# A change to a kernel

A Trainium2 kernel in Tile. Each change is traced through the code before it is run; then its result is given, and at the end why.

## The inputs

From the reference program:

~~~python
D_MODEL = 1024
BATCH = 1
SEQ = 512
DEPTH = 1
CHUNK = 64
Q_BLOCK = 128
DA_HEADS = 4
DA_HEAD_DIM = 64
DA_WIDTH = DA_HEADS * 2 * DA_HEAD_DIM
SB_HEADS = 8
SB_HEAD_DIM = 64
SB_WIDTH = SB_HEADS * SB_HEAD_DIM
MIX_WIDTH = DA_WIDTH + SB_WIDTH
IN_WIDTH = 3 * DA_WIDTH + 3 * SB_WIDTH
REL_BUCKETS = 32
REL_MAX_DIST = 128
N_GROUPS = 4
EXPERTS_PER_GROUP = 8
N_EXPERTS = N_GROUPS * EXPERTS_PER_GROUP
TOP_K = 2
EXPERT_HIDDEN = 512
MOE_BLOCK = 256
EPS = 1e-6
CTX_LEN = 256
GRID_W = 64
FOURIER_GROUPS = 4
FOURIER_GROUP_DIM = 128
FOURIER_WIDTH = FOURIER_GROUPS * FOURIER_GROUP_DIM
MLA_HEADS = 8
QK_NOPE_DIM = 64
QK_ROPE_DIM = 32
V_HEAD_DIM = 64
Q_LORA_RANK = 256
KV_LORA_RANK = 128
MIX_WIDTH_2 = FOURIER_WIDTH + MLA_HEADS * V_HEAD_DIM
KV_COL = FOURIER_WIDTH + Q_LORA_RANK
IN_WIDTH_2 = FOURIER_WIDTH + Q_LORA_RANK + KV_LORA_RANK + QK_ROPE_DIM
D_FF = -(-8 * D_MODEL // (3 * 256)) * 256
ROPE_BASE = 10000.0
NORM_EPS = 1e-6
_drawn_inputs = setup_inputs
def setup_inputs(seed=0):
    out = dict(first_inputs(seed))
    for name, value in second_inputs(seed + 1).items():
        if name != "x":
            out[name + "_2"] = value
    return out
def setup_inputs(seed=0):
    import zlib
    import numpy as np
    out = dict(_drawn_inputs(seed))
    spreads = {}
    factors = {'qn_g': 2.677,
     'kn_g': 3.153,
     'lam_q1': 62.068,
     'sb_out_g': 2.824,
     'b_router_g': 53.608,
     'b_router_e': 6.544,
     'ctx_2': 3.155,
     'g_q_a_2': 8.0,
     'g_kv_a_2': 2.978,
     'lam_k2': 2.77,
     'subln_g': 4.071,
     'g_ffn': 2.86,
     'b_ada_2': 3.83,
     'g_post_mix_2': 4.877,
     'g_pre_ffn_2': 3.261,
     'g_post_ffn_2': 4.54}
    for name, (base, spread) in spreads.items():
        noise = np.random.default_rng([zlib.crc32(name.encode()), seed]).standard_normal(out[name].shape)
        drawn = base * np.exp(spread * noise) if base else spread * noise
        out[name] = __import__('jax').numpy.asarray(drawn.astype(out[name].dtype))
    for name, factor in factors.items():
        out[name] = (out[name] * factor).astype(out[name].dtype)
    return out
~~~

## The kernel

This version passes the check below. Parts that the changes do not touch are left out, as marked.

~~~python
import contextlib
import math
import numpy as np
import concourse.bass as bass
from concourse import mybir
F32 = mybir.dt.float32
F32R = mybir.dt.float32r
BF16 = mybir.dt.bfloat16
I32 = mybir.dt.int32
AF = mybir.ActivationFunctionType
ALU = mybir.AluOpType
AX = mybir.AxisListType
PSUM = bass.MemoryType.PSUM
DRAM = bass.MemoryType.DRAM
P = 128
S = 512
D = 1024
NT = S // P
KD = D // P
EPS = 1e-6
NEG = -1e30
def constants():
    c = {}
    q = np.arange(P)
    c["sq"] = np.concatenate([
        np.eye(P),
        np.where(q[None, :] < q[:, None], 0.0, NEG),
        q[:, None] < q[None, :],
        q[:, None] % 32 == np.arange(2)[None, :],
    ], axis=1).astype(np.float32)
    tok = np.arange(S)
    f = np.float32(10000.0) ** (-np.arange(8, dtype=np.float32) / np.float32(8))
    ang = np.stack([(tok // 64)[:, None].astype(np.float32) * f, (tok % 64)[:, None].astype(np.float32) * f], 1)
    rope = np.stack([np.cos(ang), np.sin(ang)], 1)
    c["rope"] = np.ascontiguousarray(rope.reshape(NT, P, 32).transpose(1, 0, 2)).astype(np.float32)
    a = 2 * np.pi / S * (np.outer(np.arange(S), np.arange(256)) % S)
    dft = np.stack([np.cos(a), np.sin(a)], 1)
    c["dft_t"] = np.ascontiguousarray(dft.reshape(NT, P, 2 * 256).transpose(1, 0, 2)).astype(np.float32)
    a = 2 * np.pi / P * (np.outer(q, q) % P)
    c["alt"] = np.stack([1.0 - 2.0 * (q % 2), 0.0 * q], 1).astype(np.float32)
    c["dft_c"] = (np.concatenate([np.cos(a), np.sin(a)], 1) / 256).astype(np.float32)
    c["iota"] = np.arange(S, dtype=np.float32)[None, :]
    c["tok1"] = (q[:, None] + P * np.arange(NT)[None, :] + 1).astype(np.float32)
    rel = np.arange(640) - 127 - 384
    n = np.abs(rel)
    nf = np.maximum(n, 1).astype(np.float32)
    large = 8 + (np.log(nf / np.float32(8)) / np.float32(math.log(128 / 8)) * np.float32(8)).astype(np.int32)
    large = np.minimum(large, 15)
    bucket = np.where(rel > 0, 16, 0) + np.where(n < 8, n, large)
    oh = np.zeros((32, 640), np.float32)
    oh[bucket, np.arange(640)] = 1.0
    c["onehot"] = oh
    return c
_INS = ['x', 'g_attn', 'w_in', 'qn_g', 'kn_g', 'lam_q1', 'lam_k1', 'lam_q2', 'lam_k2', 'subln_g',
        'sb_out_g', 'rel_bias', 'w_o', 'g_ffn', 'w_router_g', 'b_router_g', 'w_router_e', 'b_router_e',
        'w1', 'w3', 'w2', 'c_2', 'ctx_2', 'c_ctx_2', 'w_ada_2', 'b_ada_2', 'g_pre_mix_2', 'g_post_mix_2',
        'g_pre_ffn_2', 'g_post_ffn_2', 'w_in_2', 'g_q_a_2', 'w_q_b_2', 'g_kv_a_2', 'w_kv_b_2',
        'w_fourier_2', 'w_out_2', 'w_gate_2', 'w_up_2', 'w_down_2']
NW = 3
NW2 = 2
class K:
    def __init__(self, tc, I, out, upto=9):
        self.tc, self.nc, self.I, self.out = tc, tc.nc, I, out
        self.n = 0
        self.upto = upto
        with (
            tc.tile_pool(name="const", bufs=1) as cp,
            tc.tile_pool(name="keep", bufs=1) as kp,
            tc.tile_pool(name="wst", bufs=NW) as wp,
            tc.tile_pool(name="wsp", bufs=3) as sp,
            tc.tile_pool(name="sm", bufs=4) as sm,
            tc.tile_pool(name="dram", bufs=1, space=DRAM) as dp,
        ):
            self.cp, self.kp, self.wp, self.sp, self.sm, self.dp = cp, kp, wp, sp, sm, dp
            with self.banks(), tc.tile_pool(name="p1", bufs=1) as p1:
                self.setup()
                self.phase1(p1)
            if upto >= 2:
                with (self.banks(), tc.tile_pool(name="p2", bufs=1) as p2,
                      tc.tile_pool(name="wst2", bufs=NW2) as self.wp2):
# ... lines 81 to 87 left out
    def banks(self):
        tc = self.tc
        with (
            tc.tile_pool(name=self.name("acc"), bufs=4, space=PSUM) as self.pa,
            tc.tile_pool(name=self.name("ps"), bufs=3, space=PSUM) as self.pq,
            tc.tile_pool(name=self.name("po"), bufs=1, space=PSUM) as self.po,
        ):
            yield
    def name(self, s):
        self.n += 1
        return f"{s}_{self.n}"
    def psum(self):
        t = self.pq.tile([P, 512], F32, tag="ps", name=self.name("ps"))
        return t
    def accum(self):
        t = self.pa.tile([P, 512], F32, tag="acc", name=self.name("acc"))
        return t
    def half(self, i):
        return tuple(self.kp.tile([P, 4, S], F32R, tag=f"{b}{i}", name=self.name(f"{b}{i}")) for b in ("hi", "lo"))
    def both(self):
        return self.picker([self.half(0), self.half(1)])
    @staticmethod
    def picker(hs):
        return lambda k, s=slice(None): tuple(b[:, k % 4, s] for b in hs[k // 4])
    def big2(self):
        self.ring += 1
        p = self.wp if self.ring % (NW + NW2) < NW else self.wp2
        return p.tile([P, 4096], F32, tag="w", name=self.name("w"))
    def big(self):
        return self.wp.tile([P, 4096], F32, tag="w", name=self.name("w"))
    def chunk(self, src, new=None):
        w = (new or self.big)()
        k, n = src.shape[1], src.shape[2]
        v = w[:, :k * n].rearrange("p (k n) -> p k n", k=k)
        self.nc.sync.dma_start(v, src)
        return v
    def split(self, src):
        nc = self.nc
        m, n = src.shape
        hi = self.sp.tile([P, 512], F32R, tag="whi", name=self.name("whi"))[:m, :n]
        lo = self.sp.tile([P, 512], F32R, tag="wlo", name=self.name("wlo"))[:m, :n]
        nc.scalar.activation(hi, src, AF.Copy)
        nc.vector.tensor_tensor(lo, src, hi.bitcast(F32), ALU.subtract)
        return hi, lo
    def mm3(self, out, a, b, first, last):
        mm = self.nc.tensor.matmul
        mm(out, a[0], b[0], start=first, stop=False)
        mm(out, a[0], b[1], start=False, stop=False)
        mm(out, a[1], b[0], start=False, stop=last)
    def rsqrt(self, ss, scale, n):
        v = self.nc.vector
        m = self.sm.tile([P, 16], F32, tag="rs_m", name=self.name("rs_m"))[:, :n]
        y = self.sm.tile([P, 16], F32, tag="rs_y", name=self.name("rs_y"))[:, :n]
        t = self.sm.tile([P, 16], F32, tag="rs_t", name=self.name("rs_t"))[:, :n]
        v.tensor_scalar(m, ss, scale, EPS, ALU.mult, ALU.add)
        v.tensor_scalar(t.bitcast(I32), m.bitcast(I32), 1, None, ALU.logical_shift_right)
        v.tensor_scalar(y.bitcast(I32), t.bitcast(I32), -1.0, 1597463007.0, ALU.mult, ALU.add)
        v.tensor_scalar(m, m, -0.5, None, ALU.mult)
        for _ in range(3):
            v.tensor_tensor(t, y, y, ALU.mult)
            v.tensor_tensor(t, t, m, ALU.mult)
            v.scalar_tensor_tensor(y, t, 1.5, y, ALU.add, ALU.mult)
        return y
    def setup(self):
        nc, I, cp = self.nc, self.I, self.cp
        self.x = self.kp.tile([P, NT, D], F32, name="x_sb")
        for t in range(NT):
            nc.sync.dma_start(self.x[:, t, :], I["x"][0, t * P:(t + 1) * P, :])
        self.tmp = self.big()
        csq = self.tmp[:, D:D + 3 * P + 2]
        nc.scalar.dma_start(csq, I["sq"])
        self.ident = cp.tile([P, P], F32, name="ident")
        nc.vector.tensor_copy(self.ident, csq[:, :P])
        cb = cp.tile([P, 4 * P], BF16, name="cb")
        nc.vector.tensor_copy(cb[:, :3 * P], csq[:, :3 * P])
        self.sel = cp.tile([P, 2], F32, name="sel")
        nc.vector.tensor_copy(self.sel, csq[:, 3 * P:])
        nc.vector.memset(cb[:, 3 * P:], 1.0)
        self.identb, self.sbmask, self.tri, self.ones = (cb[:, i * P:(i + 1) * P] for i in range(4))
        rows = cp.tile([P, P], F32, name="rows")
        nc.gpsimd.memset(rows, 0.0)
        self.col = {}
        r = 0
        for nm, k in (("g_attn", 8), ("g_ffn", 8), ("g_pre_mix_2", 8), ("g_pre_ffn_2", 8), ("b_ada_2", 48),
                      ("g_q_a_2", 2), ("g_kv_a_2", 1), ("subln_g", 1)):
            nc.scalar.dma_start(rows[r:r + k, :], I[nm].rearrange("o (k p) -> (o k) p", p=P))
            self.col[nm] = r
            r += k
        for nm in ("qn_g", "kn_g", "sb_out_g"):
            for i in range(2):
                nc.scalar.dma_start(rows[r:r + 1, 64 * i:64 * i + 64], I[nm])
            self.col[nm] = r
            r += 1
        ps = self.psum()
        nc.tensor.transpose(ps[:, :P], rows, self.ident)
        self.cols = cp.tile([P, P], F32, name="cols")
        nc.vector.tensor_copy(self.cols, ps[:, :P])
        c = self.col
        nc.vector.tensor_scalar(self.cols[:, c["qn_g"]:c["qn_g"] + 1], self.cols[:, c["qn_g"]:c["qn_g"] + 1],
                                0.125, None, ALU.mult)
        nc.vector.tensor_scalar(self.cols[:, c["subln_g"]:c["subln_g"] + 1],
                                self.cols[:, c["subln_g"]:c["subln_g"] + 1],
                                1.0 - (0.8 - 0.6), None, ALU.mult)
    def cv(self, nm, k=0):
        i = self.col[nm] + k
        return self.cols[:, i:i + 1]
    def norm_rows(self, src, sq):
        nc = self.nc
        nt = src.shape[1]
        ss = self.sm.tile([P, 16], F32, tag="ss", name=self.name("ss"))
        for t in range(nt):
            nc.scalar.activation(sq[:, :D], src[:, t, :], AF.Square, accum_out=ss[:, t:t + 1])
        return self.rsqrt(ss[:, :nt], 1.0 / D, nt)
    def to_cols(self, src, dst, gain):
        nc = self.nc
        for k in range(KD):
            ps = self.psum()
            for t in range(src.shape[1]):
                nc.tensor.transpose(ps[:, t * P:(t + 1) * P], src[:, t, k * P:(k + 1) * P], self.ident)
            self.split_to(*dst(k), ps, gain(k))
    def split_to(self, hi, lo, src, gain):
        nc = self.nc
        nc.scalar.activation(hi, src, AF.Identity, scale=gain)
        nc.vector.scalar_tensor_tensor(lo, src, gain, hi.bitcast(F32), ALU.mult, ALU.subtract)
    def phase1(self, p1):
        nc, I, tc = self.nc, self.I, self.tc
        v, sc, te, gp = nc.vector, nc.scalar, nc.tensor, nc.gpsimd
        T = lambda shape, nm, dt=F32, bufs=1: p1.tile(shape, dt, tag=nm, bufs=bufs, name=self.name(nm))
# ... lines 216 to 223 left out
        tmp = self.tmp[:, 0:]
# ... lines 225 to 229 left out
        for h in range(4):
# ... lines 231 to 237 left out
            sk = self.dp.tile([P, 640], F32, name=f"skew{h}")
# ... lines 239 to 245 left out
        for i, nm in enumerate(("lam_q1", "lam_k1", "lam_q2", "lam_k2")):
# ... lines 247 to 259 left out
        dav = [T([P, S], f"dav{t}") for t in range(NT)]
        daq = T([P, 4, S], "daq")
        dak = T([P, 4, S], "dak")
        def proj_cols(c, dst):
            w = self.chunk(win[:, :, c * 512:(c + 1) * 512])
            ac = [self.accum() for _ in range(4)]
            for k in range(KD):
                wh, wl = self.split(w[:, k, :])
                for j in range(4):
                    s = slice(j * P, (j + 1) * P)
                    self.mm3(ac[j], (wh[:, s], wl[:, s]), hx(k), k == 0, k == KD - 1)
            for j in range(4):
                v.tensor_copy(dst[j], ac[j])
        def proj_rows(c):
            w = self.chunk(win[:, :, c * 512:(c + 1) * 512])
            ac = [self.accum() for _ in range(4)]
            for k in range(KD):
                wb = self.split(w[:, k, :])
                for t in range(NT):
                    s = slice(t * P, (t + 1) * P)
                    self.mm3(ac[t], hx(k, s), wb, k == 0, k == KD - 1)
            return ac
        proj_cols(3, sbq)
        proj_cols(4, sbk)
        for t, a in enumerate(proj_rows(5)):
            v.tensor_copy(sbv[t], a)
        for c, dst, g in ((0, daq, "qn_g"), (1, dak, "kn_g")):
            for t, a in enumerate(proj_rows(c)):
                raw = dst[:, t, :]
                v.tensor_copy(raw, a)
                sq = T([P, 8, 64], "nsq", bufs=2)
                sc.activation(sq, raw, AF.Square)
                ss = self.sm.tile([P, 16], F32, tag="ss", name=self.name("ss"))[:, :8]
                v.tensor_reduce(ss, sq, AX.X, ALU.add)
                rs = self.rsqrt(ss, 1.0 / 64, 8)
                gp.tensor_tensor(sq, raw.rearrange("p (h d) -> p h d", d=64),
                                 rs[:, :, None].to_broadcast([P, 8, 64]), ALU.mult)
                ps = self.psum()
                sqf = sq.rearrange("p h d -> p (h d)")
                for h in range(4):
                    te.transpose(ps[:, h * P:(h + 1) * P], sqf[:, h * P:(h + 1) * P], self.ident)
                sc.activation(raw, ps, AF.Identity, scale=self.cv(g))
        for t, a in enumerate(proj_rows(2)):
            v.tensor_copy(dav[t], a)
        ob = [self.half(0), self.half(1)]
        ho = self.picker(ob)
        def finish(o, t, nh, base, gain):
            dh = 512 // nh
            oc = T([P, 512], "oc", bufs=2)
            sc.activation(oc, o, AF.Copy)
            sq = T([P, 512], "nsq", bufs=2)
            gp.tensor_tensor(sq, oc, oc, ALU.mult)
            ss = self.sm.tile([P, 16], F32, tag="ss", name=self.name("ss"))[:, :nh]
            v.tensor_reduce(ss, sq.rearrange("p (h d) -> p h d", h=nh), AX.X, ALU.add)
            rs = self.rsqrt(ss, 1.0 / dh, nh)
            gp.tensor_tensor(sq.rearrange("p (h d) -> p h d", h=nh), oc.rearrange("p (h d) -> p h d", h=nh),
                             rs[:, :, None].to_broadcast([P, nh, dh]), ALU.mult)
            ps = self.psum()
            for j in range(4):
                te.transpose(ps[:, j * P:(j + 1) * P], sq[:, j * P:(j + 1) * P], self.ident)
            s = slice(t * P, (t + 1) * P)
            self.split_to(ob[base][0][:, :, s], ob[base][1][:, :, s],
                          ps.rearrange("p (h q) -> p h q", h=4), gain)
        def weighted(o, w, n, vt, cols):
            ps = self.psum()
            for kt in range(n // P):
                te.transpose(ps[:, kt * P:(kt + 1) * P], w[:, kt * P:(kt + 1) * P], self.ident)
            wt = T([P, S], "wt", bufs=3)
            sc.activation(wt[:, :n], ps[:, :n], AF.Copy)
            for kt in range(n // P):
                te.matmul(o, wt[:, kt * P:(kt + 1) * P], vt[kt][:, cols], start=kt == 0, stop=kt == n // P - 1)
        qpad = [T([P, 2, P], f"qpad{i}") for i in range(2)]
        for q in qpad:
            gp.memset(q, 0.0)
        def pad(i, src, s):
            q = qpad[i % 2]
            for a in range(2):
                r = slice(64 * a, 64 * a + 64)
                v.tensor_copy(q[r, a, :], src[r, s])
            return q
        ones = T([P, 1], "ones")
        gp.memset(ones, 1.0)
        ada = self.ada(T)
        unit = 0
        for t in range(NT):
            n = (t + 1) * P
            s = slice(t * P, n)
            o = self.po.tile([P, 512], F32, tag="o", name=self.name("o"))
            for j in range(4):
                z = [self.accum() for _ in range(2)]
                qp = pad(j, sbq[j], s)
                for a in range(2):
                    te.matmul(z[a][:, :n], qp[:, a, :], sbk[j][:, :n], start=True, stop=False)
                for a in range(2):
                    te.matmul(z[a][:, s], self.identb, self.sbmask, start=False, stop=True)
                for a in range(2):
                    g = T([P, S], "g", bufs=4)
                    w = T([P, S], "w", bufs=4)
                    sc.activation(g[:, :n], z[a][:, :n], AF.Sigmoid, scale=-0.125)
                    sc.activation(w[:, :n], z[a][:, :n], AF.Sigmoid, scale=0.125)
                    v.tensor_tensor_scan(g[:, 1:n][:, ::-1], g[:, 1:n][:, ::-1], ones.to_broadcast([P, n - 1]), 1.0,
                                         ALU.mult, ALU.mult)
                    (gp if a else v).tensor_tensor(w[:, :n - 1], w[:, :n - 1], g[:, 1:n], ALU.mult)
                    h = 2 * j + a
                    hs = slice(h * 64, h * 64 + 64)
                    weighted(o[:, hs], w, n, sbv, hs)
                unit += 1
                if unit % 2 == 0 and unit > 4:
                    ada()
            finish(o, t, 8, 1, self.cv("sb_out_g"))
        for t in range(NT):
            n = (t + 1) * P
            s = slice(t * P, n)
            o = self.po.tile([P, 512], F32, tag="o", name=self.name("o"))
            for h in range(4):
                z = [self.accum() for _ in range(2)]
                qp = pad(h, daq[:, t, h * P:(h + 1) * P], slice(None))
                for a in range(2):
                    te.matmul(z[a][:, :n], qp[:, a, :], dak[:, :t + 1, h * P:(h + 1) * P], start=True, stop=True)
                pr = []
                st = self.sm.tile([P, 8], F32, tag="st", name=self.name("st"))
                for a in range(2):
                    p = T([P, S], "gw"[a], bufs=4)
                    v.tensor_tensor_reduce(p[:, :n], z[a][:, :n], bias[h][:, 384 - t * P:], 1.0, -3e38,
                                           ALU.add, ALU.max, st[:, a:a + 1])
                    pr.append(p)
# ... lines 386 to 392 left out
                v.scalar_tensor_tensor(pr[1][:, :n], pr[0][:, :n], st[:, 6:7], pr[1][:, :n], ALU.mult, ALU.subtract)
                hs = slice(h * P, h * P + P)
                weighted(o[:, hs], pr[1], n, dav, hs)
                unit += 1
                if unit % 2 == 0:
                    ada()
            finish(o, t, 4, 0, self.cv("subln_g"))
        while self.ada_c < 12:
            ada()
        self.ada_end()
        wo = I["w_o"][0].rearrange("(k p) n -> p k n", p=P)
        for nh in range(2):
            cs = slice(nh * 512, nh * 512 + 512)
            w = self.chunk(wo[:, :, cs])
            ac = [self.accum() for _ in range(4)]
            for i, k in enumerate((4, 5, 6, 7, 0, 1, 2, 3)):
                wb = self.split(w[:, k, :])
                for t in range(NT):
                    s = slice(t * P, (t + 1) * P)
                    self.mm3(ac[t], ho(k, s), wb, i == 0, i == KD - 1)
            for t in range(NT):
                v.tensor_tensor(self.x[:, t, cs], ac[t], self.x[:, t, cs], ALU.add)
        self.context(T)
    def ada(self, T):
        nc, I = self.nc, self.I
        v, sc, te, gp = nc.vector, nc.scalar, nc.tensor, nc.gpsimd
        kp = self.kp
        cc = T([P, 2, KD], "cc")
        gp.dma_start(cc[:, 0, :], I["c_2"].rearrange("o (p k) -> p (o k)", k=KD))
        gp.dma_start(cc[:, 1, :], I["c_ctx_2"].rearrange("(p k) -> p k", k=KD))
        cs = T([P, KD, 32], "cs")
        gp.memset(cs, 0.0)
        for i in range(2):
            sc.activation(cs[:, :, i], cc[:, i, :], AF.Silu)
        self.mod = kp.tile([P, 48, 2], F32, name="mod")
        self.gm = self.dp.tile([2, D], F32, name="gm")
        wa = I["w_ada_2"][0].rearrange("(p k) n -> p k n", p=P)
        self.ada_c = 0
        def step():
            c = self.ada_c
            if c < 12:
                self.ada_c += 1
                self.ada_chunk(T, cs, wa, c)
        return step
    def ada_chunk(self, T, cs, wa, c):
        nc, I = self.nc, self.I
        v, sc, te, gp = nc.vector, nc.scalar, nc.tensor, nc.gpsimd
        ba = self.cols[:, self.col["b_ada_2"]:self.col["b_ada_2"] + 48]
        w = self.chunk(wa[:, :, c * 512:(c + 1) * 512])
        ps = self.psum()
        for i in range(2):
            for j in range(4):
                k = 4 * i + j
                te.matmul(ps[32 * j:32 * j + 32, :], cs[:, k, :], w[:, k, :], start=i == 0, stop=i == 1)
        ev = T([P, S], "g", bufs=4)
        sc.activation(ev, ps, AF.Copy)
        if c in (4, 5, 10, 11):
            ps = self.psum()
            te.matmul(ps[:1, :], self.sel[:, :1], ev, start=True, stop=True)
            evr = ps[:1, :]
        ps = self.psum()
        for b in range(4):
            te.matmul(ps[:, 2 * b:2 * b + 2], ev[:, b * P:(b + 1) * P], self.sel, start=True, stop=True)
        v.tensor_tensor(self.mod[:, 4 * c:4 * c + 4, :], ps[:, :8].rearrange("p (b i) -> p b i", b=4),
                        ba[:, 4 * c:4 * c + 4, None].to_broadcast([P, 4, 2]), ALU.add)
        if c in (4, 5, 10, 11):
            g, n = (c - 4) // 6, c % 2
            gs = slice(n * 512, n * 512 + 512)
            bb = T([1, 2, S], "bb")
            gp.dma_start(bb[:, 0, :], I["b_ada_2"][:, c * 512:(c + 1) * 512])
            gp.dma_start(bb[:, 1, :], I[("g_post_mix_2", "g_post_ffn_2")[g]][:, gs])
            v.tensor_tensor(bb[:, 0, :], evr, bb[:, 0, :], ALU.add)
            v.tensor_tensor(bb[:, 0, :], bb[:, 0, :], bb[:, 1, :], ALU.mult)
            gp.dma_start(self.gm[g:g + 1, gs], bb[:, 0, :])
    def ada_end(self):
        v, kp = self.nc.vector, self.kp
        self.gain = kp.tile([P, 3, KD], F32, name="gain")
        for i, (nm, m, o) in enumerate((("g_pre_mix_2", 0, 0), ("g_pre_ffn_2", 3, 0), ("g_pre_mix_2", 0, 1))):
            g = self.cols[:, self.col[nm]:self.col[nm] + KD]
            v.scalar_tensor_tensor(self.gain[:, i, :], self.mod[:, 8 * m + 8:8 * m + 16, o], 1.0, g, ALU.add, ALU.mult)
        self.shift = [self.mod[:, 0:8, 0], self.mod[:, 24:32, 0], self.mod[:, 0:8, 1]]
    def modulated(self, src, which, dst, tmp):
        nc = self.nc
        v, sc, te, gp = nc.vector, nc.scalar, nc.tensor, nc.gpsimd
        nt = src.shape[1]
        n = nt * P
        for k in range(KD):
            ps = self.psum()
            for t in range(nt):
                te.transpose(ps[:, t * P:(t + 1) * P], src[:, t, k * P:(k + 1) * P], self.ident)
            h = tmp()
            hi, lo = dst(k)
            v.tensor_scalar(h[:, :n], ps[:, :n], self.gain[:, which, k:k + 1], self.shift[which][:, k:k + 1],
                            ALU.mult, ALU.add)
            sc.activation(hi, h[:, :n], AF.Copy)
            gp.tensor_tensor(lo, h[:, :n], hi.bitcast(F32), ALU.subtract)
    def latent(self, ps, rows, ss, gains, dst):
        nc = self.nc
        n = ps.shape[1]
        rs = self.rsqrt(ss, 1.0 / n, 1)
        nc.vector.tensor_scalar(rows, ps, rs, None, ALU.mult)
        for i, (g, d) in enumerate(zip(gains, dst)):
            tp = self.psum()
            nc.tensor.transpose(tp[:, :P], rows[:, i * P:(i + 1) * P], self.ident)
            self.split_to(*d, tp[:, :P], g)
    def sumsq(self, ps, junk, ss=None):
        if ss is None:
            ss = self.sm.tile([P, 1], F32, tag="ss1", name=self.name("ss1"))
        self.nc.scalar.activation(junk, ps, AF.Square, accum_out=ss)
        return ss
    def context(self, T):
        nc, I = self.nc, self.I
        v, sc, te, gp = nc.vector, nc.scalar, nc.tensor, nc.gpsimd
        NC = 2
        xc = self.big()
        xv = xc[:, :NC * D].rearrange("p (t d) -> p t d", t=NC)
        gp.dma_start(xv, I["ctx_2"][0].rearrange("(t p) d -> p t d", p=P))
        rs = self.norm_rows(xv, xc[:, NC * D:])
        for t in range(NC):
            v.tensor_scalar(xv[:, t, :], xv[:, t, :], rs[:, t:t + 1], None, ALU.mult)
        hb = self.wp.tile([P, 4096], F32R, tag="w", name=self.name("hc"))
        hl = hb.rearrange("p (b k s) -> p b k s", b=2, k=KD)
        dst = lambda k: (hl[:, 0, k, :], hl[:, 1, k, :])
        self.modulated(xv, 2, dst, lambda: T([P, S], "g", bufs=4))
        self.kvc = [self.kp.tile([P, NC * P], F32R, name=f"kvc{i}") for i in range(2)]
        self.krc = self.kp.tile([P, NC, 32], F32, name="krc")
        w = self.chunk(I["w_in_2"][0].rearrange("(k p) n -> p k n", p=P)[:, :, 768:])
        ac = [self.accum() for _ in range(NC)]
        for k in range(KD):
            wb = self.split(w[:, k, :])
            for t in range(NC):
                s = slice(t * P, (t + 1) * P)
                self.mm3(ac[t][:, :160], [d[:, s] for d in dst(k)], wb, k == 0, k == KD - 1)
        for t in range(NC):
            s = slice(t * P, (t + 1) * P)
            r = T([P, S], "g", bufs=4)
            ss = self.sumsq(ac[t][:, :P], r[:, P:2 * P])
            self.latent(ac[t][:, :P], r[:, :P], ss, [self.cv("g_kv_a_2")], [[b[:, s] for b in self.kvc]])
            v.tensor_copy(self.krc[:, t, :], ac[t][:, P:160])
    def phase2(self, p2):
        nc, I, tc = self.nc, self.I, self.tc
        v, sc, te, gp = nc.vector, nc.scalar, nc.tensor, nc.gpsimd
        T = lambda shape, nm, dt=F32, bufs=1: p2.tile(shape, dt, tag=nm, bufs=bufs, name=self.name(nm))
        tt, ts, stt = v.tensor_tensor, v.tensor_scalar, v.scalar_tensor_tensor
        E, CAP = 32, 64
        iota = T([P, S], "iota")
        gp.dma_start(iota, I["iota"].to_broadcast([P, S]))
        g2 = T([P, KD], "g2")
        gp.dma_start(g2, I["g_ffn"].rearrange("o (p k) -> p (o k)", k=KD))
# ... lines 542 to 545 left out
        br = T([P, 36], "br")
        gp.dma_start(br[:, :4], I["b_router_g"].to_broadcast([P, 4]))
        gp.dma_start(br[:, 4:], I["b_router_e"].to_broadcast([P, E]))
        rt = T([P, NT, 4, 9], "rt")
        tok1 = T([P, NT], "tok1")
# ... lines 551 to 575 left out
        L = T([P, NT, 36], "L")
# ... lines 577 to 585 left out
        def bc(a, n):
            return a[:, :, None].to_broadcast([P, NT, n])
        def first_max(val, n, nm):
            m = T([P, NT], nm + "m")
            v.tensor_reduce(m, val, AX.X, ALU.max)
            eq = T([P, NT, 8], "eq", bufs=2)[:, :, :n]
            tt(eq, val, bc(m, n), ALU.is_equal)
            d = desc[:, None, :n].to_broadcast([P, NT, n])
            tt(eq, eq, d, ALU.mult)
            c = T([P, NT], "fm", bufs=2)
            v.tensor_reduce(c, eq, AX.X, ALU.max)
            o = T([P, NT, 8], nm + "o")[:, :, :n]
            tt(o, d, bc(c, n), ALU.is_equal)
            return m, o
        lg = L[:, :, :4]
        gm, go = first_max(lg, 4, "g")
# ... lines 602 to 606 left out
        sel = T([P, NT, 4, 8], "sel")
# ... lines 608 to 622 left out
        A = T([P, NT, 4, 8], "A")
# ... lines 624 to 636 left out
        ps = self.psum()
# ... lines 638 to 643 left out
        NB, NX = 15, S // CAP - 1
        ps = self.psum()
# ... lines 646 to 667 left out
        def weights(i):
            if i < E // 2 and i not in load:
                load[i] = [[self.chunk(I[nm][0, 2 * i + a].rearrange("(p k) n -> p k n", p=P), self.big2) for a in range(2)]
                           for nm in ("w1", "w3", "w2")]
        for g in range(4):
            G = T([P, NT, 8 * CAP], "G", F32R)
# ... lines 674 to 701 left out
        _, (nb,) = nc.values_load_multi_w_load_instructions(tabi[:, NB:], min_val=0, max_val=NB)
        with tc.For_i(0, nb, 1) as ib:
# ... lines 704 to 719 left out
            G = T([P, NT, 8 * CAP], "G", F32R)
# ... lines 721 to 740 left out
        v, sc, te, gp = nc.vector, nc.scalar, nc.tensor, nc.gpsimd
        ne = len(w1)
        m = 64 * ne
        ac = [self.accum() for _ in range(2)]
# ... lines 745 to 753 left out
        ps = self.psum()
# ... lines 755 to 774 left out
    def phase3(self):
        tc = self.tc
        with tc.tile_pool(name="mix", bufs=1) as pm:
            self.pm = pm
            self.mix = [self.pair("mix0"), None]
            with tc.tile_pool(name="lat", bufs=1) as pl:
                with self.banks():
                    with tc.tile_pool(name="p3a", bufs=1) as p:
                        self.project2(pl, p)
                with tc.tile_pool(name="p3b", bufs=1) as p:
                    self.attend2(p)
            with self.banks(), tc.tile_pool(name="p3c", bufs=1) as p:
                self.mix_out(p)
        with self.banks(), tc.tile_pool(name="p3d", bufs=1) as p:
            self.ffn(p)
    def pair(self, tag):
        t = self.pm.tile([P, 2, 4, S], F32R, tag=tag, name=self.name(tag))
        return t[:, 0], t[:, 1]
    def normed(self):
        xn = self.big().rearrange("p (t d) -> p t d", t=NT)
        rs = self.norm_rows(self.x, xn[:, 0, :])
        for t in range(NT):
            self.nc.vector.tensor_scalar(xn[:, t, :], self.x[:, t, :], rs[:, t:t + 1], None, ALU.mult)
        return xn
    def project2(self, pl, p):
        nc, I = self.nc, self.I
        v, sc, te, gp = nc.vector, nc.scalar, nc.tensor, nc.gpsimd
        T = lambda shape, nm, dt=F32, bufs=1: p.tile(shape, dt, tag=nm, bufs=bufs, name=self.name(nm))
        K = lambda shape, nm, dt=F32: pl.tile(shape, dt, name=nm)
# ... lines 804 to 809 left out
        ac = [self.accum() for _ in range(NT)]
# ... lines 811 to 831 left out
        ac = [self.accum() for _ in range(4)]
# ... lines 833 to 841 left out
        tmp = self.big()
# ... lines 843 to 855 left out
        db = self.wp.tile([P, 4096], F32R, tag="w", name=self.name("dh"))
# ... lines 857 to 864 left out
        for g in range(4):
# ... lines 866 to 890 left out
            gp.tensor_tensor(lo, f, hi.bitcast(F32), ALU.subtract)
    def rotate(self, dst, src, t, T):
        v = self.nc.vector
        nh = src.shape[1]
        h = lambda a, i: a.rearrange("p h (a b f) -> p h a b f", a=2, b=2)[:, :, :, i, :]
        cos, sin = (self.rope[:, t, None, 2 * i:2 * i + 2, :].to_broadcast([P, nh, 2, 8]) for i in range(2))
        tm = T([P, 4, 8, 2, 8], "rot")
        m = [tm[:, i, :nh] for i in range(4)]
        for i in range(2):
            v.tensor_tensor(m[2 * i], h(src, i), cos, ALU.mult)
            v.tensor_tensor(m[2 * i + 1], h(src, 1 - i), sin, ALU.mult)
        v.tensor_tensor(h(dst, 0), m[0], m[1], ALU.subtract)
        v.tensor_tensor(h(dst, 1), m[2], m[3], ALU.add)
    def attend2(self, p):
        nc, I, tc = self.nc, self.I, self.tc
        v, sc, te, gp = nc.vector, nc.scalar, nc.tensor, nc.gpsimd
        T = lambda shape, nm, dt=F32, bufs=1: p.tile(shape, dt, tag=nm, bufs=bufs, name=self.name(nm))
        scale = 96.0 ** -0.5
# ... lines 909 to 911 left out
        with (
            tc.tile_pool(name="ps_s", bufs=2, space=PSUM) as pss,
            tc.tile_pool(name="ps_t", bufs=1, space=PSUM) as pst,
            tc.tile_pool(name="ps_o", bufs=2, space=PSUM) as pso,
        ):
            one = lambda: pso.tile([P, 512], F32, tag="o", name=self.name("o"))
            for g in range(2):
# ... lines 919 to 926 left out
                kb = self.wp.tile([P, 4096], F32R, tag="w", name=self.name("kT"))
                kT = [kb[:, :3072].rearrange("p (h s) -> p h s", h=4), T([P, 4, 768], "kT", F32R)]
                vt = T([P, 6, 4, 64], "vt")
                rows = lambda: T([P, 4, 96], "rows", bufs=2)
                def columns(r, dst, s):
                    ps = one()
                    for h in range(4):
                        te.transpose(ps[:96, h * P:(h + 1) * P], r[:, h, :], self.ident)
                    pv = ps[:96].rearrange("p (h s) -> p h s", h=4)
                    sc.activation(dst[0][:96, :, s], pv, AF.Copy)
                    v.tensor_tensor(dst[1][:96, :, s], pv, dst[0][:96, :, s].bitcast(F32), ALU.subtract)
# ... lines 938 to 957 left out
                for hp in range(2):
                    for t in range(NT):
                        s = slice(t * P, (t + 1) * P)
                        pT = []
                        for a in range(2):
                            h = 2 * hp + a
                            z = pss.tile([P, 1024], F32, tag="s", name=self.name("s"))
                            for c in (slice(0, 512), slice(512, 768)):
                                self.mm3(z[:, c], [b[:96, h, s] for b in qT], [b[:96, h, c] for b in kT], True, True)
                            st = self.sm.tile([P, 8], F32, tag="st", name=self.name("st"))
# ... lines 968 to 973 left out
                            tr = pst.tile([P, 1024], F32, tag="t", name=self.name("t"))
# ... lines 975 to 990 left out
    def post_gain(self, p, i):
        g = p.tile([P, D], F32, name=f"gmb{i}")
        self.nc.gpsimd.dma_start(g, self.gm[i:i + 1, :].to_broadcast([P, D]))
        return g
    def add_normed(self, y, ss, gm, t):
        nc = self.nc
        s = self.sm.tile([P, 1], F32, tag="ss1", name=self.name("ss1"))
        nc.vector.tensor_tensor(s, ss[:, 0:1], ss[:, 1:2], ALU.add)
        rs = self.rsqrt(s, 1.0 / D, 1)
        nc.vector.scalar_tensor_tensor(y, y, rs, gm, ALU.mult, ALU.mult)
        nc.vector.tensor_tensor(self.x[:, t, :], self.x[:, t, :], y, ALU.add)
    def mix_out(self, p):
        nc, I = self.nc, self.I
        v, sc = nc.vector, nc.scalar
        wo = I["w_out_2"][0].rearrange("(k p) n -> p k n", p=P)
        ho = self.picker(self.mix)
        gm = self.post_gain(p, 0)
        y = self.big().rearrange("p (t d) -> p t d", t=NT)
        ss = self.sm.tile([P, NT, 2], F32, tag="ssy", name=self.name("ssy"))
# ... lines 1010 to 1022 left out
    def ffn(self, p):
        nc, I = self.nc, self.I
        v, sc, te, gp = nc.vector, nc.scalar, nc.tensor, nc.gpsimd
        T = lambda shape, nm, dt=F32, bufs=1: p.tile(shape, dt, tag=nm, bufs=bufs, name=self.name(nm))
        hx = self.both()
        self.modulated(self.normed(), 1, hx, lambda: T([P, S], "h", bufs=2))
        NF = 22
        gm = self.post_gain(p, 1)
# ... lines 1031 to 1051 left out
        ss = self.sm.tile([P, NT, 2], F32, tag="ssy", name=self.name("ssy"))
# ... lines 1053 to 1070 left out
def kernel(**inputs):
# ... lines 1072 to 1076 left out
    for name, a in {**{n: inputs[n] for n in _INS}, **constants()}.items():
        a = np.ascontiguousarray(a)
        arrays[f"in_{name}_dram"] = a
        args[name] = nc.dram_tensor(f"in_{name}_dram", a.shape, mybir.dt.from_np(a.dtype), kind="ExternalInput").ap()
    out = nc.dram_tensor("out_0_dram", (1, S, D), F32, kind="ExternalOutput").ap()
# ... lines 1082 to 1086 left out
~~~

## The check

Each version is built for the chip and then run in the instruction-level simulator with its race detector on. The run must end, and the outputs must be finite and agree with the reference within bounds. A version can fail by a data race, a semaphore race, a deadlock, NaN or inf, wrong values, a read of memory that it has not written, or a refusal by the build. The simulator fills memory that was never written with NaN and refuses most reads of bytes that still belong to an earlier tile. Tile gives a tile its slot at its first write; tiles of one tag take their slots in the order in which the code first writes them, while other ready work may be reordered; a deadlock over slots is found when the kernel is built. The race detector takes semaphore waits and drains, with what follows from them, as order. Queue order serves between TensorE's matmuls and transposes, except in the row-tile case below; on another engine it does not order a compute instruction's write after an earlier compute instruction's read, whatever the distance. It also counts as data races, when nothing orders them, two engines on one PSUM bank and 32-partition quadrant, reads included; two matmuls from different row tiles of one tiling mode into one bank and quadrant; and two Pool instructions in which different Q7 cores both read or both write the same 16 partitions, the cores being counted from each operand's start partition. A wait on an engine's compute instruction covers its earlier compute instructions. Most reads of SBUF or PSUM bytes last written under another tensor's name are refused, padding included.

## Change 1, to the kernel above

~~~diff
--- before.py
+++ after.py
@@ -26,7 +26,6 @@
         np.eye(P),
         np.where(q[None, :] < q[:, None], 0.0, NEG),
         q[:, None] < q[None, :],
-        q[:, None] % 32 == np.arange(2)[None, :],
     ], axis=1).astype(np.float32)
     tok = np.arange(S)
     f = np.float32(10000.0) ** (-np.arange(8, dtype=np.float32) / np.float32(8))
@@ -154,22 +153,19 @@
         for t in range(NT):
             nc.sync.dma_start(self.x[:, t, :], I["x"][0, t * P:(t + 1) * P, :])
         self.tmp = self.big()
-        csq = self.tmp[:, D:D + 3 * P + 2]
+        csq = self.tmp[:, D:D + 3 * P]
         nc.scalar.dma_start(csq, I["sq"])
         self.ident = cp.tile([P, P], F32, name="ident")
         nc.vector.tensor_copy(self.ident, csq[:, :P])
         cb = cp.tile([P, 4 * P], BF16, name="cb")
         nc.vector.tensor_copy(cb[:, :3 * P], csq[:, :3 * P])
-        self.sel = cp.tile([P, 2], F32, name="sel")
-        nc.vector.tensor_copy(self.sel, csq[:, 3 * P:])
-        nc.vector.memset(cb[:, 3 * P:], 1.0)
         self.identb, self.sbmask, self.tri, self.ones = (cb[:, i * P:(i + 1) * P] for i in range(4))
         rows = cp.tile([P, P], F32, name="rows")
         nc.gpsimd.memset(rows, 0.0)
         self.col = {}
         r = 0
         for nm, k in (("g_attn", 8), ("g_ffn", 8), ("g_pre_mix_2", 8), ("g_pre_ffn_2", 8), ("b_ada_2", 48),
-                      ("g_q_a_2", 2), ("g_kv_a_2", 1), ("subln_g", 1)):
+                      ("g_q_a_2", 2), ("g_kv_a_2", 1), ("subln_g", 1), ("g_post_mix_2", 8), ("g_post_ffn_2", 8)):
             nc.scalar.dma_start(rows[r:r + k, :], I[nm].rearrange("o (k p) -> (o k) p", p=P))
             self.col[nm] = r
             r += k
@@ -283,29 +279,10 @@
         proj_cols(4, sbk)
         for t, a in enumerate(proj_rows(5)):
             v.tensor_copy(sbv[t], a)
-        for c, dst, g in ((0, daq, "qn_g"), (1, dak, "kn_g")):
-            for t, a in enumerate(proj_rows(c)):
-                raw = dst[:, t, :]
-                v.tensor_copy(raw, a)
-                sq = T([P, 8, 64], "nsq", bufs=2)
-                sc.activation(sq, raw, AF.Square)
-                ss = self.sm.tile([P, 16], F32, tag="ss", name=self.name("ss"))[:, :8]
-                v.tensor_reduce(ss, sq, AX.X, ALU.add)
-                rs = self.rsqrt(ss, 1.0 / 64, 8)
-                gp.tensor_tensor(sq, raw.rearrange("p (h d) -> p h d", d=64),
-                                 rs[:, :, None].to_broadcast([P, 8, 64]), ALU.mult)
-                ps = self.psum()
-                sqf = sq.rearrange("p h d -> p (h d)")
-                for h in range(4):
-                    te.transpose(ps[:, h * P:(h + 1) * P], sqf[:, h * P:(h + 1) * P], self.ident)
-                sc.activation(raw, ps, AF.Identity, scale=self.cv(g))
-        for t, a in enumerate(proj_rows(2)):
-            v.tensor_copy(dav[t], a)
-        ob = [self.half(0), self.half(1)]
-        ho = self.picker(ob)
-        def finish(o, t, nh, base, gain):
+        osb = T([P, 4, S], "osb")
+        def finish(o, t, nh, put):
             dh = 512 // nh
-            oc = T([P, 512], "oc", bufs=2)
+            oc = T([P, 512], "oc")
             sc.activation(oc, o, AF.Copy)
             sq = T([P, 512], "nsq", bufs=2)
             gp.tensor_tensor(sq, oc, oc, ALU.mult)
@@ -318,8 +295,7 @@
             for j in range(4):
                 te.transpose(ps[:, j * P:(j + 1) * P], sq[:, j * P:(j + 1) * P], self.ident)
             s = slice(t * P, (t + 1) * P)
-            self.split_to(ob[base][0][:, :, s], ob[base][1][:, :, s],
-                          ps.rearrange("p (h q) -> p h q", h=4), gain)
+            put(s, ps.rearrange("p (h q) -> p h q", h=4))
         def weighted(o, w, n, vt, cols):
             ps = self.psum()
             for kt in range(n // P):
@@ -340,21 +316,20 @@
         ones = T([P, 1], "ones")
         gp.memset(ones, 1.0)
         ada = self.ada(T)
-        unit = 0
         for t in range(NT):
             n = (t + 1) * P
             s = slice(t * P, n)
             o = self.po.tile([P, 512], F32, tag="o", name=self.name("o"))
             for j in range(4):
-                z = [self.accum() for _ in range(2)]
+                z = [self.psum() for _ in range(2)]
                 qp = pad(j, sbq[j], s)
                 for a in range(2):
                     te.matmul(z[a][:, :n], qp[:, a, :], sbk[j][:, :n], start=True, stop=False)
                 for a in range(2):
                     te.matmul(z[a][:, s], self.identb, self.sbmask, start=False, stop=True)
                 for a in range(2):
-                    g = T([P, S], "g", bufs=4)
-                    w = T([P, S], "w", bufs=4)
+                    g = T([P, S], "g", bufs=3)
+                    w = T([P, S], "w", bufs=3)
                     sc.activation(g[:, :n], z[a][:, :n], AF.Sigmoid, scale=-0.125)
                     sc.activation(w[:, :n], z[a][:, :n], AF.Sigmoid, scale=0.125)
                     v.tensor_tensor_scan(g[:, 1:n][:, ::-1], g[:, 1:n][:, ::-1], ones.to_broadcast([P, n - 1]), 1.0,
@@ -363,23 +338,39 @@
                     h = 2 * j + a
                     hs = slice(h * 64, h * 64 + 64)
                     weighted(o[:, hs], w, n, sbv, hs)
-                unit += 1
-                if unit % 2 == 0 and unit > 4:
-                    ada()
-            finish(o, t, 8, 1, self.cv("sb_out_g"))
+            finish(o, t, 8, lambda s, p: sc.activation(osb[:, :, s], p, AF.Identity, scale=self.cv("sb_out_g")))
+        for c, dst, g in ((0, daq, "qn_g"), (1, dak, "kn_g")):
+            for t, a in enumerate(proj_rows(c)):
+                raw = dst[:, t, :]
+                v.tensor_copy(raw, a)
+                sq = T([P, 8, 64], "nsq", bufs=2)
+                sc.activation(sq, raw, AF.Square)
+                ss = self.sm.tile([P, 16], F32, tag="ss", name=self.name("ss"))[:, :8]
+                v.tensor_reduce(ss, sq, AX.X, ALU.add)
+                rs = self.rsqrt(ss, 1.0 / 64, 8)
+                gp.tensor_tensor(sq, raw.rearrange("p (h d) -> p h d", d=64),
+                                 rs[:, :, None].to_broadcast([P, 8, 64]), ALU.mult)
+                ps = self.psum()
+                sqf = sq.rearrange("p h d -> p (h d)")
+                for h in range(4):
+                    te.transpose(ps[:, h * P:(h + 1) * P], sqf[:, h * P:(h + 1) * P], self.ident)
+                sc.activation(raw, ps, AF.Identity, scale=self.cv(g))
+        for t, a in enumerate(proj_rows(2)):
+            v.tensor_copy(dav[t], a)
+        oda = self.half(0)
         for t in range(NT):
             n = (t + 1) * P
             s = slice(t * P, n)
             o = self.po.tile([P, 512], F32, tag="o", name=self.name("o"))
             for h in range(4):
-                z = [self.accum() for _ in range(2)]
+                z = [self.psum() for _ in range(2)]
                 qp = pad(h, daq[:, t, h * P:(h + 1) * P], slice(None))
                 for a in range(2):
                     te.matmul(z[a][:, :n], qp[:, a, :], dak[:, :t + 1, h * P:(h + 1) * P], start=True, stop=True)
                 pr = []
                 st = self.sm.tile([P, 8], F32, tag="st", name=self.name("st"))
                 for a in range(2):
-                    p = T([P, S], "gw"[a], bufs=4)
+                    p = T([P, S], "gw"[a], bufs=3)
                     v.tensor_tensor_reduce(p[:, :n], z[a][:, :n], bias[h][:, 384 - t * P:], 1.0, -3e38,
                                            ALU.add, ALU.max, st[:, a:a + 1])
                     pr.append(p)
@@ -393,25 +384,26 @@
                 v.scalar_tensor_tensor(pr[1][:, :n], pr[0][:, :n], st[:, 6:7], pr[1][:, :n], ALU.mult, ALU.subtract)
                 hs = slice(h * P, h * P + P)
                 weighted(o[:, hs], pr[1], n, dav, hs)
-                unit += 1
-                if unit % 2 == 0:
-                    ada()
-            finish(o, t, 4, 0, self.cv("subln_g"))
+            finish(o, t, 4, lambda s, p: self.split_to(oda[0][:, :, s], oda[1][:, :, s], p, self.cv("subln_g")))
+        wo = I["w_o"][0].rearrange("(k p) n -> p k n", p=P)
+        def out_proj(k0, part):
+            w = self.chunk(wo[:, k0:k0 + 4, :])
+            for n in range(2):
+                cs = slice(n * 512, n * 512 + 512)
+                ac = [self.accum() for _ in range(4)]
+                for k in range(4):
+                    wb = self.split(w[:, k, cs])
+                    ob = part(k)
+                    for t in range(NT):
+                        s = slice(t * P, (t + 1) * P)
+                        self.mm3(ac[t], [b[:, s] for b in ob], wb, k == 0, k == 3)
+                for t in range(NT):
+                    v.tensor_tensor(self.x[:, t, cs], ac[t], self.x[:, t, cs], ALU.add)
+        out_proj(4, lambda k: self.split(osb[:, k, :]))
         while self.ada_c < 12:
             ada()
-        self.ada_end()
-        wo = I["w_o"][0].rearrange("(k p) n -> p k n", p=P)
-        for nh in range(2):
-            cs = slice(nh * 512, nh * 512 + 512)
-            w = self.chunk(wo[:, :, cs])
-            ac = [self.accum() for _ in range(4)]
-            for i, k in enumerate((4, 5, 6, 7, 0, 1, 2, 3)):
-                wb = self.split(w[:, k, :])
-                for t in range(NT):
-                    s = slice(t * P, (t + 1) * P)
-                    self.mm3(ac[t], ho(k, s), wb, i == 0, i == KD - 1)
-            for t in range(NT):
-                v.tensor_tensor(self.x[:, t, cs], ac[t], self.x[:, t, cs], ALU.add)
+        out_proj(0, lambda k: [b[:, k, :] for b in oda])
+        self.ada_end(T)
         self.context(T)
     def ada(self, T):
         nc, I = self.nc, self.I
@@ -424,8 +416,8 @@
         gp.memset(cs, 0.0)
         for i in range(2):
             sc.activation(cs[:, :, i], cc[:, i, :], AF.Silu)
-        self.mod = kp.tile([P, 48, 2], F32, name="mod")
-        self.gm = self.dp.tile([2, D], F32, name="gm")
+        self.mod = kp.tile([P, 64], F32, name="mod")
+        self.adr = self.dp.tile([4, 2, 6 * D], F32, name="adr")
         wa = I["w_ada_2"][0].rearrange("(p k) n -> p k n", p=P)
         self.ada_c = 0
         def step():
@@ -444,33 +436,38 @@
             for j in range(4):
                 k = 4 * i + j
                 te.matmul(ps[32 * j:32 * j + 32, :], cs[:, k, :], w[:, k, :], start=i == 0, stop=i == 1)
-        ev = T([P, S], "g", bufs=4)
+        ev = T([P, S], "g", bufs=3)
         sc.activation(ev, ps, AF.Copy)
-        if c in (4, 5, 10, 11):
-            ps = self.psum()
-            te.matmul(ps[:1, :], self.sel[:, :1], ev, start=True, stop=True)
-            evr = ps[:1, :]
+        cs = slice(c * 512, c * 512 + 512)
+        for i in range(2 if c < 4 else 1):
+            gp.dma_start(self.adr[:, i, cs], ev[i:97 + i:32, :])
+    def ada_end(self, T):
+        nc, kp = self.nc, self.kp
+        v, te, gp = nc.vector, nc.tensor, nc.gpsimd
+        ra = T([P, S], "wt", bufs=3).rearrange("p (j c) -> p j c", j=4)[:64]
+        for i, n in enumerate((48, 16)):
+            gp.dma_start(ra[48 * i:48 * i + n], self.adr[:, i, :n * P].rearrange("j (b p) -> b j p", p=P))
         ps = self.psum()
-        for b in range(4):
-            te.matmul(ps[:, 2 * b:2 * b + 2], ev[:, b * P:(b + 1) * P], self.sel, start=True, stop=True)
-        v.tensor_tensor(self.mod[:, 4 * c:4 * c + 4, :], ps[:, :8].rearrange("p (b i) -> p b i", b=4),
-                        ba[:, 4 * c:4 * c + 4, None].to_broadcast([P, 4, 2]), ALU.add)
-        if c in (4, 5, 10, 11):
-            g, n = (c - 4) // 6, c % 2
-            gs = slice(n * 512, n * 512 + 512)
-            bb = T([1, 2, S], "bb")
-            gp.dma_start(bb[:, 0, :], I["b_ada_2"][:, c * 512:(c + 1) * 512])
-            gp.dma_start(bb[:, 1, :], I[("g_post_mix_2", "g_post_ffn_2")[g]][:, gs])
-            v.tensor_tensor(bb[:, 0, :], evr, bb[:, 0, :], ALU.add)
-            v.tensor_tensor(bb[:, 0, :], bb[:, 0, :], bb[:, 1, :], ALU.mult)
-            gp.dma_start(self.gm[g:g + 1, gs], bb[:, 0, :])
-    def ada_end(self):
-        v, kp = self.nc.vector, self.kp
+        for j in range(4):
+            te.matmul(ps[:, :64], ra[:, j, :], self.ident[:64, :64], start=j == 0, stop=j == 3)
+        ba = self.cols[:, self.col["b_ada_2"]:self.col["b_ada_2"] + 48]
+        v.tensor_tensor(self.mod[:, :48], ps[:, :48], ba, ALU.add)
+        v.tensor_tensor(self.mod[:, 48:], ps[:, 48:64], ba[:, :16], ALU.add)
+        gm = T([P, 16], "gmc")
+        for i, nm in enumerate(("g_post_mix_2", "g_post_ffn_2")):
+            g = self.cols[:, self.col[nm]:self.col[nm] + KD]
+            v.tensor_tensor(gm[:, 8 * i:8 * i + 8], self.mod[:, 16 + 24 * i:24 + 24 * i], g, ALU.mult)
+        ps = self.psum()
+        te.transpose(ps[:16, :P], gm, self.ident)
+        gr = T([16, P], "gmr")
+        v.tensor_copy(gr, ps[:16, :P])
+        self.gm = self.dp.tile([2, D], F32, name="gm")
+        gp.dma_start(self.gm.rearrange("i (k p) -> (i k) p", p=P), gr)
         self.gain = kp.tile([P, 3, KD], F32, name="gain")
-        for i, (nm, m, o) in enumerate((("g_pre_mix_2", 0, 0), ("g_pre_ffn_2", 3, 0), ("g_pre_mix_2", 0, 1))):
+        for i, (nm, m) in enumerate((("g_pre_mix_2", 8), ("g_pre_ffn_2", 32), ("g_pre_mix_2", 56))):
             g = self.cols[:, self.col[nm]:self.col[nm] + KD]
-            v.scalar_tensor_tensor(self.gain[:, i, :], self.mod[:, 8 * m + 8:8 * m + 16, o], 1.0, g, ALU.add, ALU.mult)
-        self.shift = [self.mod[:, 0:8, 0], self.mod[:, 24:32, 0], self.mod[:, 0:8, 1]]
+            v.scalar_tensor_tensor(self.gain[:, i, :], self.mod[:, m:m + 8], 1.0, g, ALU.add, ALU.mult)
+        self.shift = [self.mod[:, i:i + 8] for i in (0, 24, 48)]
     def modulated(self, src, which, dst, tmp):
         nc = self.nc
         v, sc, te, gp = nc.vector, nc.scalar, nc.tensor, nc.gpsimd
@@ -513,7 +510,7 @@
         hb = self.wp.tile([P, 4096], F32R, tag="w", name=self.name("hc"))
         hl = hb.rearrange("p (b k s) -> p b k s", b=2, k=KD)
         dst = lambda k: (hl[:, 0, k, :], hl[:, 1, k, :])
-        self.modulated(xv, 2, dst, lambda: T([P, S], "g", bufs=4))
+        self.modulated(xv, 2, dst, lambda: T([P, S], "g", bufs=3))
         self.kvc = [self.kp.tile([P, NC * P], F32R, name=f"kvc{i}") for i in range(2)]
         self.krc = self.kp.tile([P, NC, 32], F32, name="krc")
         w = self.chunk(I["w_in_2"][0].rearrange("(k p) n -> p k n", p=P)[:, :, 768:])
@@ -525,7 +522,7 @@
                 self.mm3(ac[t][:, :160], [d[:, s] for d in dst(k)], wb, k == 0, k == KD - 1)
         for t in range(NC):
             s = slice(t * P, (t + 1) * P)
-            r = T([P, S], "g", bufs=4)
+            r = T([P, S], "g", bufs=3)
             ss = self.sumsq(ac[t][:, :P], r[:, P:2 * P])
             self.latent(ac[t][:, :P], r[:, :P], ss, [self.cv("g_kv_a_2")], [[b[:, s] for b in self.kvc]])
             v.tensor_copy(self.krc[:, t, :], ac[t][:, P:160])
~~~

### Trace

1. The hunks, in order.
- `constants`: `c["sq"]` drops its 2-column selector and is now 3*128 = 384 columns.
- `setup`: `csq` becomes `self.tmp[:, D:D + 3 * P]`. The `self.sel` tile and its copy go, and so does `nc.vector.memset(cb[:, 3 * P:], 1.0)`. `rows` gains `g_post_mix_2` and `g_post_ffn_2`, 8 rows each.
- `phase1`: the q/k norms and the v projection move behind the first attention loop. `osb` [P,4,512] is new, `finish` takes a `put` callback, `oc` goes from 2 buffers to 1, and `g`/`w` go from 4 to 3. `z` moves from tag `acc` to tag `ps`. The interleaved `ada()` calls go, and `out_proj` runs twice.
- `ada`: `mod` is [P,64]; DRAM `adr` is [4,2,6144].
- `ada_chunk`: the selector matmuls and `bb` go; `ev` rows are sent to `adr` by DMA.
- `ada_end(T)`: reads back through `ra` (tag `wt`), sums by matmul, then builds `gmc`, `gmr`, `gm`, `gain` and `shift`.
- `context`: tag `g` with 3 buffers, twice.

2. Selector hunk. The DMA destination is 384 columns and `I["sq"]` is [128,384], so the shapes agree. The printed readers are `csq[:, :P]` and `csq[:, :3 * P]`, both inside it. `self.sel` was read in `ada_chunk` only, and those matmuls are removed.

3. The removed memset. `cb = cp.tile([P, 4 * P], BF16, name="cb")` still has 512 columns. Its only remaining printed write is `nc.vector.tensor_copy(cb[:, :3 * P], csq[:, :3 * P])`, which covers 0..383. The next line still builds four views with `for i in range(4)`. The view i=3 is `self.ones` = columns 384..511, 256 bytes per partition. Who writes those bytes under the name `cb`? The removed memset did, and no added line replaces it. The new `ones = T([P, 1], "ones")` context is a separate local tile in p1 and does not touch `cb`. The bytes stay unwritten.

4. Is `self.ones` read? The printed lines show `self.identb` and `self.sbmask` in the first attention loop, and no read of `self.tri` or `self.ones`. Lines 624 to 636 and 638 to 643 of `phase2` are left out; they lie between the assignment matrix `A` and the block table. A strict triangle `q[:, None] < q[None, :]` beside an all-ones square is the pair that a running count over 128-token tiles needs: within a tile, and over whole earlier tiles. The unseen lines are not settled by this. The reader remains inferred, while the missing writer is certain.

5. Gain columns. The row counts are 8+8+8+8+48+2+1+1 = 84, plus 16 = 100, plus 3 = 103, which is at most 128. The source `[1,1024]` under `"o (k p) -> (o k) p"` gives 8 rows. `gp.memset(rows, 0.0)` covers the rest before the transpose. This place closes.

6. First attention loop, PSUM. Tag `ps` has 3 slots. For j=0, z0 and z1 take two, and `weighted` for a=0 takes the third. `weighted` for a=1 needs one back; z0 is released by its two sigmoids, which depend on neither later tile. For j=3 the pattern is the same, and `finish` needs a slot after the weights have been copied out. Can `g`/`w` block at 3 slots? Each pair is last read by the product and the transposes before the third following pair. There is no cycle. `o` has one slot, released by the `oc` copy. The banks are 4+3+1 = 8.

7. `half(0)` reuse. `oda = self.half(0)` reuses `hi0`/`lo0`, which `hx` reads. All `proj_rows` calls, for c = 5, 0, 1 and 2, are written before `oda`, and the first loop writes only `osb`. The old block picker mapped k=4..7 to the `base` 1 buffers, which held the `sb_out_g` result; `out_proj(4, ...)` now reads `osb` with w_o blocks 4..7. `out_proj(0, ...)` reads `oda` with blocks 0..3. The mapping is kept.

8. `out_proj`. `wo[:, k0:k0 + 4, :]` is 4*1024 = 4096 elements, which fills one `w` tile. `w[:, k, cs]` is [128,512]. In the k0=4 call each k takes two `whi`/`wlo` slots of three. At k=1, `wb` takes the third, and `ob` waits for a k=0 slot, which the 12 matmuls of k=0 release. They wait on nothing later. The sums are split into two additions to `x` in fp32, which is only a rounding change.

9. `ada_chunk`. The partition slice `i:97+i:32` gives 0,32,64,96 for i=0 and 1,33,65,97 for i=1, four rows stepped through dim 0. `sc.activation(ev, ps, AF.Copy)` writes all of them, since the four j outputs cover 128 partitions. Chunk 0 writes both inputs at columns 0..511, chunk 3 both at 1536..2047, and chunk 11 only i=0 at 5632..6143. The reads in `ada_end` are `:6144` for i=0 and `:2048` for i=1, so every byte read has been written.

10. `ada_end`. `ra` rows 0..47 and 48..63 are filled over all four j. The matmul has K=64, M=128, N=64 with `self.ident[:64, :64]`, and `start=j == 0` opens one group, so column b holds the j sum for block b. `mod[:, :48]` adds all biases and `mod[:, 48:]` adds `ba[:, :16]`. The gates are 16..23 (chunks 4,5) and 40..47 (chunks 10,11), the same blocks as before. The gains start at 8, 32 and 56 and the shifts at 0, 24 and 48; the old expressions give 8, 32, and 8 of the context input. The transpose of `gm` [128,16] gives [16,128], copied by VectorE from PSUM to SBUF and then sent by DMA. No DMA touches PSUM, as the Trainium skill's PSUM page demands. The values agree.

11. Space in p1. `osb` adds 8192 bytes per partition. `oc` returns 2048, `g` and `w` 2048 each and `bb` 4096, which is 10240 before the two small new tiles of 64 and 512 bytes. The total does not grow.

12. Weighing. The reworked arithmetic and slot order close. What remains is step 3: a 128x128 bf16 block that is still exposed as `self.ones` has lost its only writer. If the routing count in the left-out lines reads it, the operand is memory never written, filled with NaN. That is met in every schedule, before any wrong number could be compared. The likely failure is a read of unwritten memory; the same cause could be reported as NaN. A pass requires that nothing reads `self.ones`, which the retained fourth view argues against.

Verdict before the run: it reads memory that it has not written, or goes out of bounds (chance of passing: 13 in 100).

### Result

The version read memory that it had not written, or went out of bounds.

~~~text
RuntimeError: Attempt to read data for sbuf tensor cb_93 (id: 9) accessed memory that's uninitialized
~~~

## Trying a fix

Step 3 of the trace found this fault. The message's `cb_93` is the `cb` tile, whose columns 384 to 511, the view `self.ones`, lost their only printed writer, the memset. The reader is likely in the left-out routing lines. The repair restores that one line.

~~~diff
--- before.py
+++ after.py
@@ -160,4 +160,5 @@
         cb = cp.tile([P, 4 * P], BF16, name="cb")
         nc.vector.tensor_copy(cb[:, :3 * P], csq[:, :3 * P])
+        nc.vector.memset(cb[:, 3 * P:], 1.0)
         self.identb, self.sbmask, self.tri, self.ones = (cb[:, i * P:(i + 1) * P] for i in range(4))
         rows = cp.tile([P, P], F32, name="rows")
~~~

The copy writes columns 0 to 383 of `cb` and the memset 384 to 511, so all four views have a writer again, as in the passing version. No tile is added. The risk is a second fault that the first one hid: the `adr` round trip, the later `half(0)` tiles or a view of the new `mod` layout in left-out lines. The traced places close, so a pass is likely. Chance of passing: 85 in 100.

The patched version passed the check.

The pass confirms that restoring the memset is enough for the simulator; the patched version was not run on a chip. It cures the fault by supplying the ones, and gives up only the removal of that line. The run does not identify the reader, which the try guessed at in left-out lines. The printed lines show no second place to mend. The other hunks passed together; none was tested alone.

## Why change 1 failed

The rule that decides the case is that in most reads of SBUF or PSUM every byte read must have a writer under that tile's name; it comes from the check's description and the message. Before the change, the deleted memset kept it for the fourth view, beside the copy that still fills the first three. It also supplied the value 1.0 that the operand is meant to hold. By the code, a chip would be harmed too: it would use whatever bytes the slot held in place of ones (not run).

The trace in hindsight. Step 3 decided it, but it calls `ones = T([P, 1], "ones")` new, while the diff shows it as an unchanged context line. Step 4 inferred the reader from left-out lines; the message settles that the unwritten part of `cb` is read, not which instruction reads it or that it is the routing count. Step 7's statement that `hx` reads `hi0`/`lo0` also rests on left-out lines. The pass of the patched version settles, for the simulator, the doubts about the reuse of `half(0)` and the `adr` round trip; all of those lines stand unchanged there.

To carry over. When a cleanup removes a tile and its setup lines, check each deleted neighbouring write against the remaining views of other tiles: a view that is still created over columns whose only writer went is unwritten memory for any reader.
